# A change to a kernel

A Trainium2 kernel in Tile. Each change is traced through the code before it is run; then its result is given, and at the end why.

## The inputs

From the reference program:

~~~python
D_MODEL = 1024
BATCH = 1
SEQ = 512
DEPTH = 1
SSD_EXPAND = 2
D_SSD = SSD_EXPAND * D_MODEL
SSD_HEADDIM = 64
SSD_HEADS = D_SSD // SSD_HEADDIM
SSD_GROUPS = 8
SSD_STATE = 128
SSD_CONV = 4
SSD_CHUNK = 128
D_XBC = D_SSD + 2 * SSD_GROUPS * SSD_STATE
POOL_WINDOWS = (2, 4, 8, 16)
POOL_GROUPS = len(POOL_WINDOWS)
D_POOL = D_MODEL
POOL_GDIM = D_POOL // POOL_GROUPS
N_BRANCHES = 2
SPLIT_OFFSETS = (D_SSD, D_SSD + D_XBC, D_SSD + D_XBC + SSD_HEADS, D_SSD + D_XBC + SSD_HEADS + D_POOL)
D_IN_PROJ = D_SSD + D_XBC + SSD_HEADS + D_POOL + N_BRANCHES * D_MODEL
N_EXPERTS = 64
TOP_K = 8
N_EXPERT_GROUPS = 8
EXPERTS_PER_GROUP = N_EXPERTS // N_EXPERT_GROUPS
TOPK_GROUPS = 4
D_EXPERT = 256
D_SHARED = 256
ROUTED_SCALE = 2.5
MOE_BLOCK = 128
N_ADA = 6
EPS = 1e-6
kernel_name = 'hybrid_ssd_pool_moe_block'
~~~

The reference program's inputs, by name, type and shape:

~~~text
x: float32 [1, 512, 1024]
c: float32 [1, 1024]
w_ada: float32 [1, 1024, 6144]
b_ada: float32 [1, 6144]
norm_mix_g: float32 [1, 1024]
w_in: float32 [1, 1024, 9248]
conv_w: float32 [1, 4, 4096]
conv_b: float32 [1, 4096]
dt_bias: float32 [1, 32]
A_log: float32 [1, 32]
D_skip: float32 [1, 32]
ssd_norm_g: float32 [1, 2048]
pool_w: float32 [1, 4, 256, 256]
pool_scale: float32 [1, 1024]
w_br_ssd: float32 [1, 2048, 1024]
w_br_pool: float32 [1, 1024, 1024]
w_out: float32 [1, 1024, 1024]
norm_ffn_g: float32 [1, 1024]
w_router: float32 [1, 1024, 64]
router_bias: float32 [1, 64]
we_gate: float32 [1, 64, 1024, 256]
we_up: float32 [1, 64, 1024, 256]
we_down: float32 [1, 64, 256, 1024]
ws_gate: float32 [1, 1024, 256]
ws_up: float32 [1, 1024, 256]
ws_down: float32 [1, 256, 1024]
final_norm_g: float32 [1024]
~~~

## The kernel

This version passes the check below.

~~~python
from contextlib import ExitStack
import numpy as np
import concourse.bass as bass
import concourse.bacc as bacc
import concourse.tile as tile
from concourse import mybir
from concourse.bass_utils import run_bass_kernel_spmd
from concourse.masks import make_identity
from concourse._compat import with_exitstack
F32 = mybir.dt.float32
F32R = mybir.dt.float32r
BF16 = mybir.dt.bfloat16
I32 = mybir.dt.int32
AF = mybir.ActivationFunctionType
ALU = mybir.AluOpType
AX = mybir.AxisListType
PSUM = bass.MemoryType.PSUM
DRAM = bass.MemoryType.DRAM
P = 128
T = 512
NT = 4
D = 1024
NK = 8
H = 32
G = 8
E = 64
EPS = 1e-6
OFF_Z, OFF_X, OFF_B, OFF_C, OFF_DT, OFF_XP, OFF_G = 0, 2048, 4096, 5120, 6144, 6176, 7200
WINDOWS = (2, 4, 8, 16)
class Ctx:
    pass
def split(k, raw, h, l):
    nc = k.nc
    nc.scalar.copy(h, raw)
    nc.vector.tensor_sub(l, raw, h.bitcast(F32))
def load_unit(k, pairs, n=2048):
    nc = k.nc
    raw = k.raw.tile([P, 2048], F32, name="raw", tag="raw")[:, :n]
    for view, src in pairs:
        nc.sync.dma_start(view(raw), src)
    h = k.hp.tile([P, 2048], F32R, name="wh", tag="wh")[:, :n]
    l = k.lp.tile([P, 2048], F32R, name="wl", tag="wl")[:, :n]
    split(k, raw, h, l)
    return h, l
def mm3(k, out, sh, sl, mh, ml, first, last):
    nc = k.nc
    nc.tensor.matmul(out, sh, mh, start=first, stop=False)
    nc.tensor.matmul(out, sh, ml, start=False, stop=False)
    nc.tensor.matmul(out, sl, mh, start=False, stop=last)
def rsqrt_mean(k, out, ss, n):
    nc = k.nc
    nc.gpsimd.tensor_scalar(out, ss, 1.0 / n, EPS, op0=ALU.mult, op1=ALU.add)
    nc.gpsimd.tensor_tensor(out, out, k.mhalf[:, :out.shape[1]], op=ALU.pow)
def constants(k):
    nc, cp, a = k.nc, k.const, k.a
    k.ident = cp.tile([P, P], F32, name="ident")
    make_identity(nc, k.ident)
    k.ones = cp.tile([P, P], F32, name="ones")
    nc.vector.memset(k.ones, 1.0)
    k.mhalf = cp.tile([P, NT], F32, name="mhalf")
    nc.vector.memset(k.mhalf, -0.5)
    k.triU = cp.tile([P, P], F32, name="triU")
    nc.gpsimd.affine_select(k.triU, k.ones, pattern=[[1, P]], compare_op=ALU.is_ge, fill=0.0, base=0, channel_multiplier=-1)
    k.sufL = cp.tile([P, P], F32, name="sufL")
    nc.gpsimd.affine_select(k.sufL, k.ones, pattern=[[-1, P]], compare_op=ALU.is_gt, fill=0.0, base=0, channel_multiplier=1)
    k.sufR = cp.tile([P, P], F32R, name="sufR")
    nc.vector.tensor_copy(k.sufR, k.sufL)
    k.cw = cp.tile([P, 128], F32, name="cw")
    k.cb = cp.tile([P, 32], F32, name="cb")
    k.ng = cp.tile([P, 16], F32, name="ng")
    k.psc = cp.tile([P, 8], F32, name="psc")
    with nc.allow_non_contiguous_dma(reason="small per-channel parameters"):
        nc.gpsimd.dma_start(k.ng.rearrange("p (g j) -> p g j", j=2), a.ssd_norm_g[0].rearrange("(g p j) -> p g j", g=G, j=2))
        nc.gpsimd.dma_start(k.psc.rearrange("p (g j) -> p g j", j=2), a.pool_scale[0].rearrange("(g p j) -> p g j", g=4, j=2))
    rec = cp.tile([P, 16], F32, name="rec")
    nc.gpsimd.iota(rec, pattern=[[1, 16]], base=1, channel_multiplier=0, allow_small_or_imprecise_dtypes=True)
    k.rec = cp.tile([P, 16], F32, name="recip")
    nc.vector.reciprocal(k.rec, rec)
    def rowb(src, n, name):
        t = cp.tile([P, n], F32, name=name)
        nc.gpsimd.dma_start(t, src.partition_broadcast(P))
        return t
    k.g1 = cp.tile([P, 8], F32, name="g1")
    with nc.allow_non_contiguous_dma(reason="small per-channel parameters"):
        nc.gpsimd.dma_start(k.g1, a.b_ada[0, 2048:3072].rearrange("(b p) -> p b", p=P))
    k.dtb = rowb(a.dt_bias[0], H, "dtb")
    k.negA = rowb(a.A_log[0], H, "negA")
    k.dsk = rowb(a.D_skip[0], H, "dsk")
def conv_params(k, pool, ps):
    nc, a = k.nc, k.a
    cwr = pool.tile([P, P], F32, name="cwr")
    nc.gpsimd.dma_start(cwr, a.conv_w[0].rearrange("j (b p) -> (j b) p", p=P))
    t = ps.tile([P, 512], F32, name="tr", tag="tr")
    nc.tensor.transpose(t[:, :P], cwr, k.ident)
    nc.vector.tensor_copy(k.cw, t[:, :P])
    cbr = pool.tile([32, P], F32, name="cbr")
    nc.gpsimd.dma_start(cbr, a.conv_b[0].rearrange("(b p) -> b p", p=P))
    t = ps.tile([P, 512], F32, name="tr", tag="tr")
    nc.tensor.transpose(t[:, :32], cbr, k.ident[:32, :32])
    nc.vector.tensor_copy(k.cb, t[:, :32])
def ada_acc(k, acc, u):
    nc = k.nc
    w = k.raw.tile([P, 2048], F32, name="raw", tag="raw")
    wv = w.rearrange("p (k f) -> p k f", k=NK)
    nc.sync.dma_start(wv, k.a.w_ada[0].rearrange("(p k) f -> p k f", k=NK)[:, :, u * 256:(u + 1) * 256])
    nc.vector.tensor_scalar(acc, wv[:, 0, :], k.cact[:, 0:1], None, op0=ALU.mult)
    for i in range(1, NK):
        nc.vector.scalar_tensor_tensor(acc, wv[:, i, :], k.cact[:, i:i + 1], acc, op0=ALU.mult, op1=ALU.add)
def ada_row(k, u):
    nc, pool = k.nc, k.wk
    acc = pool.tile([P, 256], F32, name="adacc")
    ada_acc(k, acc, u)
    if u < 12:
        ps = k.tr.tile([P, 512], F32, name="tr", tag="tr")
        for i in range(2):
            nc.tensor.matmul(ps[:, i:i + 1], acc[:, i * P:(i + 1) * P], k.ones[:, 0:1], start=True, stop=True)
        c = slice((u - 8) * 2, (u - 8) * 2 + 2)
        nc.vector.tensor_add(k.g1[:, c], ps[:, :2], k.g1[:, c])
        return
    br = pool.tile([1, 256], F32, name="adab")
    nc.gpsimd.dma_start(br, k.a.b_ada[:, u * 256:(u + 1) * 256])
    ps = k.tr.tile([P, 512], F32, name="tr", tag="tr")
    nc.tensor.matmul(ps[0:1, :256], k.ones[:, 0:1], acc, start=True, stop=True)
    row = pool.tile([1, 256], F32, name="adar")
    nc.vector.tensor_add(row, ps[0:1, :256], br)
    nc.gpsimd.dma_start(k.modrow[:, (u - 8) * 256:(u - 7) * 256], row)
def z_tile(k, t, h, l, zs, n):
    nc = k.nc
    ps = k.mm.tile([P, 512], F32, name="mm", tag="mm")
    ts_ = slice(t * P, (t + 1) * P)
    for kk in range(NK):
        mm3(k, ps[:, :n], k.uh[:, kk, ts_], k.ul[:, kk, ts_], h[:, kk, :], l[:, kk, :], kk == 0, kk == NK - 1)
    nc.scalar.activation(zs[:, t, :], ps[:, :256], AF.Silu)
    if n > 256:
        nc.vector.tensor_add(k.dt[:, t, :], ps[:, 256:288], k.dtb)
def prologue(k, pool):
    nc, a = k.nc, k.a
    cin = pool.tile([P, NK], F32, name="cin")
    nc.sync.dma_start(cin, a.c[0].rearrange("(p k) -> p k", k=NK))
    k.cact = k.const.tile([P, NK], F32, name="cact")
    nc.scalar.activation(k.cact, cin, AF.Silu)
    bcol = pool.tile([P, 16], F32, name="bcol")
    nc.gpsimd.dma_start(bcol.rearrange("p (s k) -> p s k", s=2), a.b_ada[0, :2048].rearrange("(s p k) -> p s k", s=2, k=NK))
    gcol = pool.tile([P, NK], F32, name="gcol")
    nc.gpsimd.dma_start(gcol, a.norm_mix_g[0].rearrange("(p k) -> p k", k=NK))
    xs = []
    for t in range(NT):
        x = pool.tile([P, D], F32, name="xin", bufs=4)
        nc.scalar.dma_start(x, a.x[0, t * P:(t + 1) * P, :])
        xs.append(x)
    constants(k)
    conv_params(k, pool, k.tr)
    ss = pool.tile([P, NT], F32, name="pss")
    inv = pool.tile([P, NT], F32, name="pinv")
    xT = pool.tile([P, NK, T], F32, name="xT")
    sq = pool.tile([P, D], F32, name="psq")
    for t in range(NT):
        nc.scalar.activation(sq, xs[t], AF.Square, accum_out=ss[:, t:t + 1])
        rsqrt_mean(k, inv[:, t:t + 1], ss[:, t:t + 1], D)
        nc.vector.tensor_scalar(xs[t], xs[t], inv[:, t:t + 1], None, op0=ALU.mult)
        xv = xs[t].rearrange("p (q k) -> p k q", k=NK)
        for hf in range(2):
            ps = k.tr.tile([P, 512], F32, name="tr", tag="tr")
            for q in range(4):
                nc.tensor.transpose(ps[:, q * P:(q + 1) * P], xv[:, hf * 4 + q, :], k.ident)
            nc.scalar.copy(xT[:, hf * 4:hf * 4 + 4, t * P:(t + 1) * P], ps.rearrange("p (q t) -> p q t", q=4))
    acc = pool.tile([P, 2048], F32, name="pacc")
    for u in range(8):
        ada_acc(k, acc[:, u * 256:(u + 1) * 256], u)
    cols = k.tr.tile([P, 512], F32, name="tr", tag="tr")
    accv = acc.rearrange("p (s q k) -> p s k q", s=2, k=NK)
    for s in range(2):
        for kk in range(NK):
            nc.tensor.matmul(cols[:, s * NK + kk:s * NK + kk + 1], accv[:, s, kk, :], k.ones[:, 0:1], start=True, stop=True)
    mod = pool.tile([P, 16], F32, name="modc")
    nc.vector.tensor_add(mod, cols[:, :16], bcol)
    acol = pool.tile([P, NK], F32, name="acol")
    nc.vector.scalar_tensor_tensor(acol, mod[:, 8:16], 1.0, gcol, op0=ALU.add, op1=ALU.mult)
    for kk in range(NK):
        uf = pool.tile([P, T], F32, name="uf", bufs=2)
        nc.vector.tensor_scalar(uf, xT[:, kk, :], acol[:, kk:kk + 1], mod[:, kk:kk + 1], op0=ALU.mult, op1=ALU.add)
        split(k, uf, k.uh[:, kk, :], k.ul[:, kk, :])
    z0 = pool.tile([P, NK, 288], F32, name="z0")
    wv = a.w_in[0].rearrange("(p k) f -> p k f", k=NK)
    nc.sync.dma_start(z0[:, :, 0:256], wv[:, :, OFF_Z:OFF_Z + 256])
    nc.sync.dma_start(z0[:, :, 256:288], wv[:, :, OFF_DT:OFF_DT + H])
    z0h = pool.tile([P, NK, 288], F32R, name="z0h")
    z0l = pool.tile([P, NK, 288], F32R, name="z0l")
    split(k, z0, z0h, z0l)
    k.zs0 = k.zp.tile([P, NT, 256], F32, name="zs", tag="zs")
    for t in range(NT):
        z_tile(k, t, z0h, z0l, k.zs0, 288)
    n = NT * H
    v = k.dt.rearrange("p t h -> p (t h)")
    e = pool.tile([P, n], F32, name="spe")
    nc.vector.scalar_tensor_tensor(e, v, -1.0, v, op0=ALU.mult, op1=ALU.min)
    nc.scalar.activation(e, e, AF.Exp)
    w = pool.tile([P, n], F32, name="spw")
    nc.vector.tensor_scalar(w, e, 2.0, None, op0=ALU.add)
    nc.vector.reciprocal(w, w)
    nc.vector.tensor_mul(w, w, e)
    w2 = pool.tile([P, n], F32, name="spw2")
    nc.vector.tensor_mul(w2, w, w)
    s = pool.tile([P, n], F32, name="sps")
    nc.vector.tensor_scalar(s, w2, 2.0 / 17, 2.0 / 15, op0=ALU.mult, op1=ALU.add)
    for d in (13, 11, 9, 7, 5, 3, 1):
        nc.vector.tensor_mul(s, s, w2)
        nc.vector.tensor_scalar(s, s, 2.0 / d, None, op0=ALU.add)
    nc.vector.tensor_mul(s, s, w)
    nc.vector.scalar_tensor_tensor(v, v, 0.0, s, op0=ALU.max, op1=ALU.add)
    nc.scalar.activation(k.negA, k.negA, AF.Exp)
    av = pool.tile([P, NT, H], F32, name="av")
    nc.vector.scalar_tensor_tensor(av, k.dt, -1.0, k.negA[:, None, :].to_broadcast([P, NT, H]), op0=ALU.mult, op1=ALU.mult)
    avr = pool.tile([P, NT, H], F32R, name="avr")
    nc.vector.tensor_copy(avr, av)
    nc.vector.tensor_copy(k.ah, avr.bitcast(F32))
    nc.vector.tensor_sub(k.al, av, k.ah)
    ps = k.tr.tile([P, 512], F32, name="tr", tag="tr")
    af = av.rearrange("p t h -> p (t h)")
    for i, (m, o) in enumerate(((k.triU, k.ecs), (k.sufL, k.dec), (k.ones, k.cdec))):
        nc.tensor.matmul(ps[:, i * n:(i + 1) * n], m, af, start=True, stop=True)
        nc.scalar.activation(o.rearrange("p t h -> p (t h)"), ps[:, i * n:(i + 1) * n], AF.Exp)
def conv_block(k, ps, blk, out):
    nc = k.nc
    cv = k.wk.tile([P, T], F32, name="cv", bufs=2)
    nc.scalar.activation(cv, ps, AF.Identity, bias=k.cb[:, blk:blk + 1], scale=k.cw[:, 96 + blk:97 + blk])
    for sft in (1, 2, 3):
        j = 3 - sft
        nc.vector.scalar_tensor_tensor(cv[:, sft:], ps[:, :T - sft], k.cw[:, j * 32 + blk:j * 32 + blk + 1], cv[:, sft:],
                                       op0=ALU.mult, op1=ALU.add)
    nc.scalar.activation(out, cv, AF.Silu)
def project_T(k, wh, wl, sl):
    ps = k.mm.tile([P, 512], F32, name="mm", tag="mm")
    for kk in range(NK):
        mm3(k, ps, wh[:, kk, sl], wl[:, kk, sl], k.uh[:, kk, :], k.ul[:, kk, :], kk == 0, kk == NK - 1)
    return ps
def w_in_unit(k, c0):
    wv = k.a.w_in[0].rearrange("(p k) f -> p k f", k=NK)
    v3 = lambda t: t.rearrange("p (k f) -> p k f", k=NK)
    h, l = load_unit(k, [(v3, wv[:, :, c0:c0 + 256])])
    return v3(h), v3(l)
def w_in_unit2(k, c0, c1):
    wv = k.a.w_in[0].rearrange("(p k) f -> p k f", k=NK)
    v3 = lambda t: t.rearrange("p (k f) -> p k f", k=NK)
    h, l = load_unit(k, [(lambda t: v3(t)[:, :, 0:128], wv[:, :, c0:c0 + 128]),
                         (lambda t: v3(t)[:, :, 128:256], wv[:, :, c1:c1 + 128])])
    return v3(h), v3(l)
def branch_out(k, wrows, yh, yl, acc, first):
    nc = k.nc
    vj = lambda t: t.rearrange("p (j d) -> p j d", j=2)
    wh, wl = load_unit(k, [(vj, wrows.rearrange("(p j) d -> p j d", j=2))])
    wh, wl = vj(wh), vj(wl)
    for db in range(8):
        ps = k.mm.tile([P, 512], F32, name="mm", tag="mm")
        for j in range(2):
            sl = slice(db * P, (db + 1) * P)
            mm3(k, ps, wh[:, j, sl], wl[:, j, sl], yh[:, j, :], yl[:, j, :], j == 0, j == 1)
        if first:
            nc.scalar.copy(acc[:, db, :], ps)
        else:
            nc.vector.tensor_add(acc[:, db, :], acc[:, db, :], ps)
        if db % 2 == 1:
            yield
def ssd_project(k, g, r):
    nc, wk = k.nc, k.wk
    xh, xl = w_in_unit(k, OFF_X + g * 256)
    bh, bl = w_in_unit2(k, OFF_B + g * 128, OFF_C + g * 128)
    r.xsT = wk.tile([P, 2, T], F32, name="xsT", bufs=2)
    for m in range(2):
        conv_block(k, project_T(k, xh, xl, slice(m * P, (m + 1) * P)), 2 * g + m, r.xsT[:, m, :])
        yield
    r.BT = wk.tile([P, T], F32, name="BT", bufs=2)
    r.CT = wk.tile([P, T], F32, name="CT", bufs=2)
    conv_block(k, project_T(k, bh, bl, slice(0, P)), 16 + g, r.BT)
    yield
    conv_block(k, project_T(k, bh, bl, slice(P, 2 * P)), 24 + g, r.CT)
    yield
    if g == 0:
        r.zs = k.zs0
    else:
        zh, zl = w_in_unit(k, OFF_Z + g * 256)
        r.zs = k.zp.tile([P, NT, 256], F32, name="zs", tag="zs")
        for t in range(NT):
            z_tile(k, t, zh, zl, r.zs, 256)
            if t % 2 == 1:
                yield
def ssd_scan(k, g, r):
    nc, wk = k.nc, k.wk
    h4 = slice(4 * g, 4 * g + 4)
    xsT, BT, CT, zs = r.xsT, r.BT, r.CT, r.zs
    xsr = wk.tile([P, NT, 4, 64], F32, name="xsr")
    xdt = wk.tile([P, NT, 4, 64], F32, name="xdt")
    xdec = wk.tile([P, 3, 4, 64], F32, name="xdec")
    for hf in range(2):
        ps = k.tr.tile([P, 512], F32, name="tr", tag="tr")
        for q in range(2):
            t = hf * 2 + q
            for m in range(2):
                nc.tensor.transpose(ps[:, q * 256 + m * P:q * 256 + (m + 1) * P], xsT[:, m, t * P:(t + 1) * P], k.ident)
        pv = ps.rearrange("p (t h d) -> p t h d", t=2, h=4)
        th = slice(hf * 2, hf * 2 + 2)
        nc.vector.tensor_mul(xdt[:, th], pv, k.dt[:, th, h4, None].to_broadcast([P, 2, 4, 64]))
        nc.scalar.copy(xsr[:, th], pv)
    nc.gpsimd.tensor_mul(xdec, xdt[:, 0:3], k.dec[:, 0:3, h4, None].to_broadcast([P, 3, 4, 64]))
    nc.gpsimd.tensor_mul(xsr, xsr, k.dsk[:, None, h4, None].to_broadcast([P, NT, 4, 64]))
    yield
    Bt = wk.tile([P, 3, P], F32, name="Bt")
    ps = k.tr.tile([P, 512], F32, name="tr", tag="tr")
    for c in range(3):
        nc.tensor.transpose(ps[:, c * P:(c + 1) * P], BT[:, c * P:(c + 1) * P], k.ident)
    nc.scalar.copy(Bt.rearrange("p c n -> p (c n)"), ps[:, :3 * P])
    cbm = wk.tile([P, NT, P], F32, name="cbm")
    ps = k.tr.tile([P, 512], F32, name="tr", tag="tr")
    for c in range(NT):
        nc.tensor.matmul(ps[:, c * P:(c + 1) * P], BT[:, c * P:(c + 1) * P], CT[:, c * P:(c + 1) * P], start=True, stop=True)
    nc.vector.tensor_mul(cbm, ps.rearrange("p (c l) -> p c l", c=NT), k.triU[:, None, :].to_broadcast([P, NT, P]))
    yield
    Lts = []
    tri = k.triU[:, None, :].to_broadcast([P, 4, P])
    def decay(c):
        mh = wk.tile([P, 4, P], F32R, name="movh", bufs=1)
        ml = wk.tile([P, 4, P], F32R, name="movl", bufs=1)
        nc.vector.tensor_mul(mh, tri, k.ah[:, c, h4, None].to_broadcast([P, 4, P]))
        nc.vector.tensor_mul(ml, tri, k.al[:, c, h4, None].to_broadcast([P, 4, P]))
        ps = k.sd.tile([P, 512], F32, name="sd", tag="sd")
        nc.tensor.matmul(ps, k.sufR, mh.rearrange("p h l -> p (h l)"), start=True, stop=False)
        nc.tensor.matmul(ps, k.sufR, ml.rearrange("p h l -> p (h l)"), start=False, stop=True)
        Lt = wk.tile([P, 4, P], F32, name="Lt", bufs=2)
        nc.scalar.activation(Lt.rearrange("p h l -> p (h l)"), ps, AF.Exp)
        nc.vector.tensor_mul(Lt, Lt, cbm[:, c, None, :].to_broadcast([P, 4, P]))
        Lts.append(Lt)
    prev = [None] * NT
    def state(c):
        st = k.sd.tile([P, 512], F32, name="sd", tag="sd")
        nc.tensor.matmul(st[:, :256], Bt[:, c, :], xdec[:, c].rearrange("p h d -> p (h d)"), start=True, stop=True)
        pr = wk.tile([P, 4, 64], F32, name="prev", bufs=2)
        sv = st[:, :256].rearrange("p (h d) -> p h d", h=4)
        if c == 0:
            nc.vector.tensor_copy(pr, sv)
        else:
            nc.vector.tensor_mul(pr, prev[c], k.cdec[:, c, h4, None].to_broadcast([P, 4, 64]))
            nc.vector.tensor_add(pr, pr, sv)
        prev[c + 1] = pr
    y = wk.tile([P, NT, 4, 64], F32, name="y")
    ss = wk.tile([P, NT], F32, name="yss", bufs=2)
    inv = wk.tile([P, NT], F32, name="yinv", bufs=2)
    def out(c):
        Lt = Lts[c]
        yd = k.sd.tile([P, 512], F32, name="sd", tag="sd")
        for h in range(4):
            nc.tensor.matmul(yd[:, h * 64:(h + 1) * 64], Lt[:, h, :], xdt[:, c, h, :], start=True, stop=True)
        if c > 0:
            nc.tensor.matmul(yd[:, 256:512], CT[:, c * P:(c + 1) * P], prev[c].rearrange("p h d -> p (h d)"), start=True, stop=True)
        ydv = yd.rearrange("p (o h d) -> p o h d", o=2, h=4)
        nc.vector.tensor_add(y[:, c], xsr[:, c], ydv[:, 0])
        if c > 0:
            yo = wk.tile([P, 4, 64], F32, name="yo", bufs=2)
            nc.vector.tensor_mul(yo, ydv[:, 1], k.ecs[:, c, h4, None].to_broadcast([P, 4, 64]))
            nc.vector.tensor_add(y[:, c], y[:, c], yo)
        yc = y[:, c].rearrange("p h d -> p (h d)")
        nc.vector.tensor_mul(yc, yc, zs[:, c, :])
        sq = wk.tile([P, 256], F32, name="ysq", tag="xpad")
        nc.scalar.activation(sq, yc, AF.Square, accum_out=ss[:, c:c + 1])
    decay(0)
    yield
    decay(1)
    state(0)
    yield
    out(0)
    state(1)
    yield
    out(1)
    decay(2)
    state(2)
    yield
    decay(3)
    yield
    out(2)
    yield
    out(3)
    rsqrt_mean(k, inv, ss, 256)
    for c in range(NT):
        yc = y[:, c].rearrange("p h d -> p (h d)")
        nc.vector.tensor_scalar(yc, yc, inv[:, c:c + 1], None, op0=ALU.mult)
    yield
    r.yh = wk.tile([P, 2, T], F32R, name="yTh")
    r.yl = wk.tile([P, 2, T], F32R, name="yTl")
    yv = y.rearrange("p c h (d j) -> p c j (h d)", j=2)
    for j in range(2):
        ps = k.tr.tile([P, 512], F32, name="tr", tag="tr")
        for c in range(NT):
            nc.tensor.transpose(ps[:, c * P:(c + 1) * P], yv[:, c, j, :], k.ident)
        gcol = k.ng[:, 2 * g + j:2 * g + j + 1]
        nc.scalar.activation(r.yh[:, j, :], ps, AF.Copy, scale=gcol)
        nc.vector.scalar_tensor_tensor(r.yl[:, j, :], ps, gcol, r.yh[:, j, :].bitcast(F32), op0=ALU.mult, op1=ALU.subtract)
def pool_group(k, gi):
    nc, a, wk = k.nc, k.a, k.wk
    w = WINDOWS[gi]
    xh, xl = w_in_unit(k, OFF_XP + gi * 256)
    ph = wk.tile([P, 2, T], F32R, name="plh")
    pl = wk.tile([P, 2, T], F32R, name="pll")
    for m in range(2):
        ps = project_T(k, xh, xl, slice(m * P, (m + 1) * P))
        xp = wk.tile([P, 16 + T], F32, name="xpad")
        nc.gpsimd.memset(xp[:, :16], 0.0)
        nc.scalar.copy(xp[:, 16:], ps)
        s = wk.tile([P, 16 + T], F32, name="pls", tag="cv", bufs=2)
        s2 = wk.tile([P, 16 + T], F32, name="pls2", tag="cv", bufs=2)
        cur, step, lo = xp, 1, 0
        for dst in (s, s2, s, s2)[:gi + 1]:
            lo += step
            nc.vector.tensor_add(dst[:, lo:], cur[:, lo:], cur[:, lo - step:16 + T - step])
            cur, step = dst, step * 2
        nc.vector.tensor_mul(cur[:, 16:16 + w - 1], cur[:, 16:16 + w - 1], k.rec[:, :w - 1])
        nc.vector.tensor_scalar(cur[:, 15 + w:], cur[:, 15 + w:], 1.0 / w, None, op0=ALU.mult)
        nc.vector.tensor_sub(cur[:, 16:], cur[:, 16:], xp[:, 16:])
        split(k, cur[:, 16:], ph[:, m, :], pl[:, m, :])
        yield
    vm = lambda t: t.rearrange("p (m d) -> p m d", m=2)
    wh, wl = load_unit(k, [(vm, a.pool_w[0, gi].rearrange("(m p) d -> p m d", p=P))], 512)
    whv = wh.rearrange("p (m q j) -> p m j q", m=2, j=2)
    wlv = wl.rearrange("p (m q j) -> p m j q", m=2, j=2)
    yh = wk.tile([P, 2, T], F32R, name="pTh")
    yl = wk.tile([P, 2, T], F32R, name="pTl")
    yield
    for j in range(2):
        ps = k.mm.tile([P, 512], F32, name="mm", tag="mm")
        for m in range(2):
            mm3(k, ps, whv[:, m, j, :], wlv[:, m, j, :], ph[:, m, :], pl[:, m, :], m == 0, m == 1)
        scol = k.psc[:, 2 * gi + j:2 * gi + j + 1]
        nc.scalar.activation(yh[:, j, :], ps, AF.Copy, scale=scol)
        nc.vector.scalar_tensor_tensor(yl[:, j, :], ps, scol, yh[:, j, :].bitcast(F32), op0=ALU.mult, op1=ALU.subtract)
    yield
    yield from branch_out(k, a.w_br_pool[0, gi * 256:(gi + 1) * 256, :], yh, yl, k.yp, gi == 0)
def weave(dense, thin, ratio):
    dense, n = iter(dense), 0
    for _ in dense:
        n += 1
        if n >= ratio:
            n -= ratio
            next(thin, None)
    for _ in thin:
        pass
def mixer(k):
    a = k.a
    rs = [Ctx() for _ in range(G)]
    def dense(g):
        if g + 1 < G:
            yield from ssd_project(k, g + 1, rs[g + 1])
        if g > 0:
            yield from branch_out(k, a.w_br_ssd[0, (g - 1) * 256:g * 256, :], rs[g - 1].yh, rs[g - 1].yl, k.ys, g == 1)
        ada_row(k, 8 + 2 * g)
        ada_row(k, 9 + 2 * g)
        if g % 2 == 1:
            yield from pool_group(k, g // 2)
    for _ in ssd_project(k, 0, rs[0]):
        pass
    for g in range(G):
        weave(dense(g), ssd_scan(k, g, rs[g]), 1)
    for _ in branch_out(k, a.w_br_ssd[0, 7 * 256:, :], rs[7].yh, rs[7].yl, k.ys, False):
        pass
def merge(k, mg):
    nc = k.nc
    mh = mg.tile([P, NK, T], F32R, name="mh")
    ml = mg.tile([P, NK, T], F32R, name="ml")
    for i in range(4):
        sh, sl = w_in_unit(k, OFF_G + i * 256)
        qh, ql = w_in_unit(k, OFF_G + D + i * 256)
        for m in range(2):
            db = 2 * i + m
            gs = mg.tile([P, T], F32, name="gs", bufs=2)
            gp = mg.tile([P, T], F32, name="gp", bufs=2)
            nc.scalar.activation(gs, project_T(k, sh, sl, slice(m * P, (m + 1) * P)), AF.Sigmoid)
            nc.scalar.activation(gp, project_T(k, qh, ql, slice(m * P, (m + 1) * P)), AF.Sigmoid)
            nc.vector.tensor_mul(gs, gs, k.ys[:, db, :])
            nc.vector.tensor_mul(gp, gp, k.yp[:, db, :])
            nc.vector.tensor_add(gs, gs, gp)
            split(k, gs, mh[:, db, :], ml[:, db, :])
    return mh, ml
def mix_out(k, mg, mh, ml):
    nc, a = k.nc, k.a
    nc.gpsimd.dma_start(k.hs, a.x[0].rearrange("(t p) d -> p t d", p=P))
    wv = a.w_out[0].rearrange("(j p) f -> p j f", p=P)
    v3 = lambda t: t.rearrange("p (j f) -> p j f", j=NK)
    for i in range(4):
        wh, wl = load_unit(k, [(v3, wv[:, :, i * 256:(i + 1) * 256])])
        wh, wl = v3(wh), v3(wl)
        for m in range(2):
            db = 2 * i + m
            ps = k.mm.tile([P, 512], F32, name="mm", tag="mm")
            sl = slice(m * P, (m + 1) * P)
            for j in range(NK):
                mm3(k, ps, wh[:, j, sl], wl[:, j, sl], mh[:, j, :], ml[:, j, :], j == 0, j == NK - 1)
            mx = mg.tile([P, T], F32, name="mx", tag="gs", bufs=2)
            nc.scalar.activation(mx, ps, AF.Copy, scale=k.g1[:, db:db + 1])
            pt = k.tr.tile([P, 512], F32, name="tr", tag="tr")
            for t in range(NT):
                nc.tensor.transpose(pt[:, t * P:(t + 1) * P], mx[:, t * P:(t + 1) * P], k.ident)
            hv = k.hs[:, :, db * P:(db + 1) * P]
            nc.vector.tensor_add(hv, hv, pt.rearrange("p (t d) -> p t d", t=NT))
def rowb(k, pool, src, name):
    t = pool.tile([P, D], F32, name=name)
    k.nc.gpsimd.dma_start(t, src.partition_broadcast(P))
    return t
def ffn_rows(k, fp, tmp):
    nc, a = k.nc, k.a
    k.sh2 = rowb(k, fp, k.modrow[0, D:2 * D], "sh2")
    k.a2 = rowb(k, fp, k.modrow[0, 2 * D:3 * D], "a2")
    gf = rowb(k, tmp, a.norm_ffn_g[0], "gf")
    nc.vector.scalar_tensor_tensor(k.a2, k.a2, 1.0, gf, op0=ALU.add, op1=ALU.mult)
    k.wr = fp.tile([P, NK, E], F32, name="wr")
    nc.gpsimd.dma_start(k.wr, a.w_router[0].rearrange("(p k) e -> p k e", k=NK))
    k.rb = fp.tile([P, E], F32, name="rb")
    nc.gpsimd.dma_start(k.rb, a.router_bias[0].partition_broadcast(P))
def ffn_norm(k, sp):
    nc = k.nc
    ss = sp.tile([P, NT], F32, name="fss")
    inv = sp.tile([P, NT], F32, name="finv")
    lg = k.ix.tile([P, NT, E], F32, name="lg", tag="ix")
    for t in range(NT):
        sq = sp.tile([P, D], F32, name="fsq", tag="uf2")
        nc.scalar.activation(sq, k.hs[:, t, :], AF.Square, accum_out=ss[:, t:t + 1])
    rsqrt_mean(k, inv, ss, D)
    for t in range(NT):
        u2 = sp.tile([P, D], F32, name="u2", bufs=2)
        nc.vector.scalar_tensor_tensor(u2, k.hs[:, t, :], inv[:, t:t + 1], k.a2, op0=ALU.mult, op1=ALU.mult)
        nc.vector.tensor_add(u2, u2, k.sh2)
        nc.sync.dma_start(k.u2d[t * P:(t + 1) * P, :], u2)
        uf = sp.tile([P, NK, P], F32, name="uf2")
        ts_ = slice(t * P, (t + 1) * P)
        turn(k, u2, (k.u2h[:, :, ts_], k.u2l[:, :, ts_]), uf)
        for kk in range(NK):
            nc.tensor.matmul(lg[:, t, :], uf[:, kk, :], k.wr[:, kk, :], start=kk == 0, stop=kk == NK - 1)
    return lg
def route(k, rp, lg):
    nc, a, mp = k.nc, k.a, k.keep
    sc = rp.tile([P, NT, E], F32, name="sc")
    nc.scalar.activation(sc, lg, AF.Sigmoid)
    ch = rp.tile([P, NT, E], F32, name="ch")
    nc.vector.tensor_add(ch, sc, k.rb[:, None, :].to_broadcast([P, NT, E]))
    top = rp.tile([P, NT * 8, 8], F32, name="top")
    chg = ch.rearrange("p t (g j) -> p (t g) j", j=8)
    for i in range(NT * 8):
        nc.vector.max(top[:, i, :], chg[:, i, :])
    gs = rp.tile([P, NT, 8], F32, name="gsc")
    nc.vector.tensor_add(gs.rearrange("p t g -> p (t g)"), top[:, :, 0], top[:, :, 1])
    low = rp.tile([P, 8, 8], F32, name="low")
    nc.gpsimd.memset(low, 1.0)
    nc.gpsimd.affine_select(low, low, pattern=[[1, 8], [-1, 8]], compare_op=ALU.is_gt, fill=0.0, base=0, channel_multiplier=0)
    gt = rp.tile([P, NT, 8, 8], F32, name="gt")
    eq = rp.tile([P, NT, 8, 8], F32, name="eq")
    other = gs[:, :, None, :].to_broadcast([P, NT, 8, 8])
    mine = gs[:, :, :, None].to_broadcast([P, NT, 8, 8])
    nc.vector.tensor_tensor(gt, other, mine, op=ALU.is_gt)
    nc.vector.tensor_tensor(eq, other, mine, op=ALU.is_equal)
    nc.vector.tensor_mul(eq, eq, low[:, None, :, :].to_broadcast([P, NT, 8, 8]))
    nc.vector.tensor_add(gt, gt, eq)
    rank = rp.tile([P, NT * 8], F32, name="rank")
    nc.vector.tensor_reduce(rank, gt.rearrange("p t g j -> p (t g) j"), axis=AX.X, op=ALU.add)
    gm = rp.tile([P, NT * 8], F32, name="gm")
    nc.vector.tensor_scalar(gm, rank, 4.0, None, op0=ALU.is_lt)
    pen = rp.tile([P, NT * 8], F32, name="pen")
    nc.vector.tensor_scalar(pen, gm, -1.0, 3.0e38, op0=ALU.add, op1=ALU.mult)
    nc.vector.tensor_mul(chg, chg, gm[:, :, None].to_broadcast([P, NT * 8, 8]))
    nc.vector.tensor_add(chg, chg, pen[:, :, None].to_broadcast([P, NT * 8, 8]))
    rep = rp.tile([P, NT, E], F32, name="rep")
    best = rp.tile([P, NT, 8], F32, name="best")
    for t in range(NT):
        nc.vector.max(best[:, t, :], ch[:, t, :])
        nc.vector.match_replace(rep[:, t, :], best[:, t, :], ch[:, t, :], -3.3e38)
    sel = rp.tile([P, NT, E], F32, name="sel")
    nc.vector.tensor_tensor(sel, rep, ch, op=ALU.is_lt)
    selb = rp.tile([P, NT, E], BF16, name="selb")
    nc.vector.tensor_copy(selb, sel)
    pos = k.ix.tile([P, NT + 1, E], F32, name="pos", tag="ix")
    onesb = rp.tile([P, P], BF16, name="onesb")
    nc.vector.memset(onesb, 1.0)
    befb = rp.tile([P, P], BF16, name="befb")
    nc.vector.tensor_sub(befb, k.triU, k.ident)
    for t in range(NT):
        for q in range(t):
            nc.tensor.matmul(pos[:, t, :], onesb, selb[:, q, :], start=q == 0, stop=False)
        nc.tensor.matmul(pos[:, t, :], befb, selb[:, t, :], start=t == 0, stop=True)
    for q in range(NT):
        nc.tensor.matmul(pos[:, NT, :], onesb, selb[:, q, :], start=q == 0, stop=q == NT - 1)
    k.posm = mp.tile([P, NT, E], F32, name="posm")
    nc.vector.scalar_tensor_tensor(k.posm, pos[:, 0:NT, :], 1.0, sel, op0=ALU.add, op1=ALU.mult)
    nc.vector.tensor_scalar(k.posm, k.posm, -1.0, None, op0=ALU.add)
    cnt = rp.tile([P, E], F32, name="cnt")
    nc.vector.tensor_copy(cnt, pos[:, NT, :])
    k.over = mp.tile([P, E], I32, name="over")
    nc.vector.tensor_scalar(k.over, cnt, float(P), None, op0=ALU.is_gt)
    k.under = mp.tile([P, E], I32, name="under")
    nc.vector.tensor_scalar(k.under, cnt, float(P), None, op0=ALU.is_le)
    k.half = mp.tile([P, E], I32, name="half")
    nc.vector.tensor_scalar(k.half, cnt, 64.0, None, op0=ALU.is_le)
    cm = rp.tile([P, 1], F32, name="cm")
    nc.vector.tensor_reduce(cm, cnt, axis=AX.X, op=ALU.max)
    k.rare = mp.tile([P, 1], I32, name="rare")
    nc.vector.tensor_scalar(k.rare, cm, 2.0 * P, None, op0=ALU.is_gt)
    w = k.wn = mp.tile([P, NT, E], F32, name="wts")
    nc.vector.tensor_mul(w, sc, sel)
    ws = rp.tile([P, NT], F32, name="wsum")
    nc.vector.tensor_reduce(ws, w, axis=AX.X, op=ALU.add)
    nc.vector.reciprocal(ws, ws)
    nc.vector.tensor_mul(w, w, ws[:, :, None].to_broadcast([P, NT, E]))
    nc.vector.tensor_scalar(w, w, 2.5, None, op0=ALU.mult)
    pc = rp.tile([P, 1], F32, name="pc")
    nc.gpsimd.iota(pc, pattern=[[0, 1]], base=0, channel_multiplier=1, allow_small_or_imprecise_dtypes=True)
    k.V = mp.tile([P, NT, E, 5], BF16, name="V")
    nc.vector.tensor_copy(k.V[:, :, :, 0], pc[:, :, None].to_broadcast([P, NT, E]))
    for t in range(NT):
        nc.gpsimd.memset(k.V[:, t, :, 1], float(128 * t - 4096))
    split_bf16(k, rp, w, [k.V[:, :, :, 2 + i] for i in range(3)])
def split_bf16(k, pool, x, parts):
    nc = k.nc
    rest = pool.tile(list(x.shape), F32, name="rest")
    for i, o in enumerate(parts):
        nc.vector.tensor_copy(o, x)
        if i < 2:
            nc.vector.tensor_sub(rest, x, o)
            x = rest
def slot_onehot(k, pm, nb):
    oh = k.wp.tile([P, NT, nb, P], BF16, name="oh", bufs=2)
    for t in range(NT):
        k.nc.vector.tensor_scalar(oh[:, t], k.iota[:, :nb, :], pm[:, t:t + 1], None, op0=ALU.is_equal)
    return oh
def slot_rows(k, oh, vv, nb):
    nc, wp = k.nc, k.wp
    ps = k.ix.tile([P, nb, 8], F32, name="ixp", tag="ix")
    for b in range(nb):
        for t in range(NT):
            nc.tensor.matmul(ps[:, b, 0:5], oh[:, t, b, :], vv[:, t, :], start=t == 0, stop=t == NT - 1)
    fx = wp.tile([P, nb, 8], F32, name="fx", bufs=2)
    nc.vector.tensor_copy(fx[:, :, 0:5], ps[:, :, 0:5])
    idx = wp.tile([P, nb], I32, name="idx", bufs=6)
    nc.vector.scalar_tensor_tensor(idx, fx[:, :, 0], 4096.0, fx[:, :, 1], op0=ALU.add, op1=ALU.add)
    wt = wp.tile([P, nb], F32, name="wt", bufs=6)
    nc.vector.tensor_reduce(wt, fx[:, :, 2:5], axis=AX.X, op=ALU.add)
    return idx, wt
def gather(k, idx, b, xg, n=P):
    k.nc.gpsimd.indirect_dma_start(out=xg[:n], out_offset=None, in_=k.u2d, bounds_check=T - 1, oob_is_err=False,
                                   in_offset=bass.IndirectOffsetOnAxis(ap=idx[0][:n, b:b + 1], axis=0))
    return xg
def turn(k, src, x, full=None):
    nc = k.nc
    xv = src.rearrange("p (q k) -> p k q", k=NK)
    for hf in range(2):
        ps = k.xt.tile([P, 512], F32, name="xt", tag="xt")
        for q in range(4):
            nc.tensor.transpose(ps[:, q * P:(q + 1) * P], xv[:, hf * 4 + q, :], k.ident)
        ks = slice(hf * 4, hf * 4 + 4)
        pv = ps.rearrange("p (q t) -> p q t", q=4)
        if full is not None:
            nc.scalar.copy(full[:, ks, :], pv)
        nc.scalar.copy(x[0][:, ks, :], pv)
        nc.vector.tensor_sub(x[1][:, ks, :], pv, x[0][:, ks, :].bitcast(F32))
    return x
def split_pair(hp, lp):
    return (hp.tile([P, 2048], F32R, name="wh", tag="wh"), lp.tile([P, 2048], F32R, name="wl", tag="wl"))
class Unit:
    def __init__(self, k):
        ring = k.raws
        self.raw = ring[k.nu % len(ring)].tile([P, 2048], F32, name="raw", tag="raw")
        k.nu += 1
    def split(self, k, pair):
        self.h, self.l = pair
        split(k, self.raw, *pair)
def load_gu(k, gate, up):
    gv, uv = (w.rearrange("(p k) f -> p k f", k=NK) for w in (gate, up))
    units = []
    for hf in range(2):
        unit = Unit(k)
        rv = unit.raw.rearrange("p (k s f) -> p k s f", k=4, s=2)
        k.nc.sync.dma_start(rv[:, :, 0, :], gv[:, hf * 4:hf * 4 + 4, :])
        k.nc.sync.dma_start(rv[:, :, 1, :], uv[:, hf * 4:hf * 4 + 4, :])
        units.append(unit)
    return units
def load_down(k, down):
    unit = Unit(k)
    k.nc.sync.dma_start(unit.raw.rearrange("p (j d) -> p j d", j=2), down.rearrange("(p j) d -> p j d", j=2))
    return unit
def gate_up_mm(k, x, units, ps=None, halves=(0, 1)):
    xh, xl = x
    if ps is None:
        ps = k.gu.tile([P, 512], F32, name="gu", tag="gu")
    for hf in halves:
        h, l = units[hf].h, units[hf].l
        for q in range(4):
            kk = hf * 4 + q
            sl = slice(q * 512, q * 512 + 512)
            mm3(k, ps, xh[:, kk, :], xl[:, kk, :], h[:, sl], l[:, sl], kk == 0, kk == NK - 1)
    return ps
def gate_act(k, ps):
    nc = k.nc
    hid = k.wp.tile([P, 256], F32, name="hid", bufs=3)
    nc.scalar.activation(hid, ps[:, :256], AF.Silu)
    nc.vector.tensor_mul(hid, hid, ps[:, 256:])
    return hid
def down_in(k, hid, hx):
    nc = k.nc
    hv = hid.rearrange("p (q j) -> p j q", j=2)
    ps = k.ht.tile([P, 2, P], F32, name="ht", tag="ht")
    for j in range(2):
        nc.tensor.transpose(ps[:, j, :], hv[:, j, :], k.ident)
    nc.scalar.copy(hx[0], ps)
    nc.vector.tensor_sub(hx[1], ps, hx[0].bitcast(F32))
    return hx
def down_half(k, hx, unit, n):
    hh, hl = hx
    wh, wl = unit.h, unit.l
    ps = k.yo.tile([P, 512], F32, name="yo", tag="yo")
    for j in range(2):
        sl = slice(j * D + n * 512, j * D + n * 512 + 512)
        mm3(k, ps, hh[:, j, :], hl[:, j, :], wh[:, sl], wl[:, sl], j == 0, j == 1)
    return ps
def down(k, hx, unit, n, y, w=None):
    ps = down_half(k, hx, unit, n)
    o = y[:, n * 512:(n + 1) * 512]
    if w is None:
        k.nc.scalar.copy(o, ps)
    else:
        k.nc.scalar.activation(o, ps, AF.Copy, scale=w)
def scatter(k, idx, b, y, n=P):
    k.nc.gpsimd.indirect_dma_start(out=k.Y, out_offset=bass.IndirectOffsetOnAxis(ap=idx[0][:n, b:b + 1], axis=0), in_=y[:n],
                                   in_offset=None, bounds_check=T - 1, oob_is_err=False, compute_op=ALU.add)
def whole_block(k, xg, idx, b, gu, dn, xT, hx):
    hid = gate_act(k, gate_up_mm(k, turn(k, xg, xT), gu))
    down_in(k, hid, hx)
    for n in range(2):
        down(k, hx, dn, n, k.yl[0], idx[1][:, b:b + 1])
    scatter(k, idx, b, k.yl[0])
def shared_expert(k, sp, gu, dn):
    nc = k.nc
    x = [tuple(u[:, :, t * P:(t + 1) * P] for u in (k.u2h, k.u2l)) for t in range(NT)]
    ps = [(k.gu if t < 2 else k.yo).tile([P, 512], F32, name="gus", tag="gu" if t < 2 else "yo") for t in range(NT)]
    for t in range(NT):
        gate_up_mm(k, x[t], gu, ps[t], (0,))
    dn.split(k, split_pair(k.hp, k.lp))
    hx = [tuple(u[:, 0:2, t * P:(t + 1) * P] for u in (k.u2h, k.u2l)) for t in range(NT)]
    for t in range(NT):
        gate_up_mm(k, x[t], gu, ps[t], (1,))
        if t > 0:
            down_in(k, hid, hx[t - 1])
        hid = gate_act(k, ps[t])
    down_in(k, hid, hx[NT - 1])
    for t in range(NT):
        y = k.yl[t % 2]
        for n in range(2):
            down(k, hx[t], dn, n, y)
        nc.sync.dma_start(k.Y[t * P:(t + 1) * P, :], y)
def experts(k, shared):
    nc, tc, a = k.nc, k.tc, k.a
    ET = mybir.EngineType
    idx, xg, gu, dn, oh, flags = {}, {}, {}, {}, {}, {}
    def load(e):
        if e < E:
            gu[e] = load_gu(k, a.we_gate[0, e], a.we_up[0, e])
            dn[e] = load_down(k, a.we_down[0, e])
    def onehot(e):
        if e < E:
            oh[e] = slot_onehot(k, k.posm[:, :, e], 2)
    def index(e):
        if e < E:
            idx[e] = slot_rows(k, oh.pop(e), k.V[:, :, e, :], 2)
    def flag(e, name, engines):
        if (e, name) not in flags:
            flags[e, name] = nc.values_load(getattr(k, name)[0:1, e:e + 1], min_val=0, max_val=1, engines=engines)
        return flags[e, name]
    def fetch(e):
        if e < E:
            xg[e] = k.xg[e % 2]
            with tc.If(flag(e, "half", (ET.Pool,))) as small:
                gather(k, idx[e], 0, xg[e], 64)
            with small.Else():
                gather(k, idx[e], 0, xg[e])
    def fetch_over(e):
        if e < E:
            with tc.If(flag(e, "over", (ET.Pool,))):
                gather(k, idx[e], 1, k.xg[2 + e % 2])
    load(0)
    for e in range(3):
        onehot(e)
        index(e)
    gather(k, idx[0], 0, k.xg[0])
    gather(k, idx[1], 0, k.xg[1])
    xg[0], xg[1] = k.xg[0], k.xg[1]
    shared()
    onehot(3)
    gu[0][0].split(k, k.gu0w[0])
    gu[0][1].split(k, k.gu1w)
    load(1)
    turn(k, xg[0], k.xT[0])
    def scatters(e, first):
        if e >= 0 and first:
            with tc.If(flag(e, "half", (ET.Pool,))) as small:
                scatter(k, idx[e], 0, k.yl[e % 2], 64)
            with small.Else():
                scatter(k, idx[e], 0, k.yl[e % 2])
        elif e >= 0:
            with tc.If(flags[e, "over"]):
                scatter(k, idx[e], 1, k.yl[e % 2])
    with tc.manual_schedule():
        fetch_over(0)
        fetch_over(1)
        for e in range(E):
            more = e + 1 < E
            xT, xnext = k.xT[e % 2], k.xT[(e + 1) % 2]
            hx, hlast = k.hx[e % 2], k.hx[(e + 1) % 2]
            fetch(e + 2)
            def last_down(n):
                if e > 0:
                    down(k, hlast, dn[e - 1], n, k.yl[(e + 1) % 2], idx[e - 1][1][:, 0:1])
            def splits():
                if more:
                    gu[e + 1][0].split(k, k.gu0w[(e + 1) % 2])
                dn[e].split(k, k.dnw[e % 2])
            with tc.If(flag(e, "under", (ET.PE, ET.Activation, ET.DVE))) as big:
                g0 = gate_up_mm(k, xT, gu[e])
                splits()
                hid = gate_act(k, g0)
                if more:
                    turn(k, xg[e + 1], xnext)
                    gu[e + 1][1].split(k, k.gu1w)
                last_down(0)
                last_down(1)
                down_in(k, hid, hx)
            with big.Else():
                turn(k, k.xg[2 + e % 2], xnext)
                g0 = gate_up_mm(k, xT, gu[e])
                splits()
                hid = gate_act(k, g0)
                g1 = gate_up_mm(k, xnext, gu[e])
                hid1 = gate_act(k, g1)
                down_in(k, hid, hx)
                if more:
                    turn(k, xg[e + 1], xnext)
                last_down(0)
                down_in(k, hid1, k.hx[2])
                last_down(1)
                if more:
                    gu[e + 1][1].split(k, k.gu1w)
                for n in range(2):
                    down(k, k.hx[2], dn[e], n, k.yl[e % 2], idx[e][1][:, 1:2])
            fetch_over(e + 2)
            scatters(e - 1, True)
            scatters(e, False)
            load(e + 2)
            index(e + 3)
            onehot(e + 4)
        e = E - 1
        for n in range(2):
            down(k, k.hx[e % 2], dn[e], n, k.yl[e % 2], idx[e][1][:, 0:1])
        scatters(e, True)
def rare_blocks(k):
    nc, tc, a = k.nc, k.tc, k.a
    r = nc.values_load(k.rare[0:1, 0:1], min_val=0, max_val=1)
    with tc.If(r):
        with nc.allow_non_contiguous_dma(reason="positions by expert, in the rare case"):
            for t in range(NT):
                nc.gpsimd.dma_start(k.pmd[:, :, t].rearrange("e p -> p e"), k.posm[:, t, :])
                nc.gpsimd.dma_start(k.pmd[:, :, NT + t].rearrange("e p -> p e"), k.wn[:, t, :])
        with tc.For_i(0, E, 1) as e:
            es = bass.ds(e, 1)
            gu = load_gu(k, a.we_gate[0, es].rearrange("o d f -> (o d) f"), a.we_up[0, es].rearrange("o d f -> (o d) f"))
            dn = load_down(k, a.we_down[0, es].rearrange("o d f -> (o d) f"))
            for u, pair in zip(gu + [dn], (k.gu0w[0], k.gu1w, k.dnw[0])):
                u.split(k, pair)
            pk = k.wp.tile([P, 2 * NT], F32, name="pk")
            nc.sync.dma_start(pk, k.pmd[es].rearrange("o p t -> (o p) t"))
            vv = k.wp.tile([P, NT, 5], BF16, name="vv")
            nc.vector.tensor_copy(vv[:, :, 0:2], k.V[:, :, 0, 0:2])
            split_bf16(k, k.wp, pk[:, NT:], [vv[:, :, 2 + i] for i in range(3)])
            for b in (2, 3):
                pm = k.wp.tile([P, NT], F32, name="pmb", bufs=2)
                nc.vector.tensor_scalar(pm, pk[:, :NT], -128.0 * b, None, op0=ALU.add)
                idx = slot_rows(k, slot_onehot(k, pm, 1), vv, 1)
                whole_block(k, gather(k, idx, 0, k.xg[3]), idx, 0, gu, dn, k.xT[0], k.hx[0])
def finish(k, fp, out):
    nc, a = k.nc, k.a
    g2 = rowb(k, fp, k.modrow[0, 3 * D:4 * D], "g2f")
    gf = rowb(k, fp, a.final_norm_g, "gfin")
    ss = fp.tile([P, NT], F32, name="oss")
    inv = fp.tile([P, NT], F32, name="oinv")
    for t in range(NT):
        acc = fp.tile([P, D], F32, name="oacc", bufs=4)
        nc.sync.dma_start(acc, k.Y[t * P:(t + 1) * P, :])
        nc.vector.tensor_mul(acc, acc, g2)
        nc.vector.tensor_add(acc, acc, k.hs[:, t, :])
        o = fp.tile([P, D], F32, name="oo", bufs=2)
        nc.scalar.activation(o, acc, AF.Square, accum_out=ss[:, t:t + 1])
        rsqrt_mean(k, inv[:, t:t + 1], ss[:, t:t + 1], D)
        nc.vector.scalar_tensor_tensor(o, acc, inv[:, t:t + 1], gf, op0=ALU.mult, op1=ALU.mult)
        nc.scalar.dma_start(out[0, t * P:(t + 1) * P, :], o)
@with_exitstack
def block_kernel(ctx, tc, a, out):
    nc = tc.nc
    k = Ctx()
    k.nc, k.tc, k.a = nc, tc, a
    ent = ctx.enter_context
    dram = ent(tc.tile_pool(name="dram", bufs=1, space=DRAM))
    k.modrow = dram.tile([1, 4096], F32, name="modrow")
    k.u2d = dram.tile([T, D], F32, name="u2d")
    k.Y = dram.tile([T, D], F32, name="Y")
    k.pmd = dram.tile([E, P, 2 * NT], F32, name="pmd")
    k.const = ent(tc.tile_pool(name="const", bufs=1))
    k.raw = ent(tc.tile_pool(name="raw", bufs=2))
    k.hp = ent(tc.tile_pool(name="hp", bufs=2))
    k.lp = ent(tc.tile_pool(name="lp", bufs=2))
    with ExitStack() as p1:
        k.mm = p1.enter_context(tc.tile_pool(name="mm", bufs=3, space=PSUM))
        k.tr = p1.enter_context(tc.tile_pool(name="tr", bufs=2, space=PSUM))
        k.sd = p1.enter_context(tc.tile_pool(name="sd", bufs=3, space=PSUM))
        for n in ("dt", "ah", "al", "ecs", "dec", "cdec"):
            setattr(k, n, k.const.tile([P, NT, H], F32, name="c_" + n))
        up = p1.enter_context(tc.tile_pool(name="up", bufs=1))
        k.uh = up.tile([P, NK, T], F32R, name="uh")
        k.ul = up.tile([P, NK, T], F32R, name="ul")
        k.wkstack = ExitStack()
        k.zp = k.wkstack.enter_context(tc.tile_pool(name="zp", bufs=2, side="right"))
        with tc.tile_pool(name="pro", bufs=1) as pro:
            prologue(k, pro)
        accp = p1.enter_context(tc.tile_pool(name="accp", bufs=1))
        k.ys = accp.tile([P, NK, T], F32, name="ys")
        k.yp = accp.tile([P, NK, T], F32, name="yp")
        k.wk = k.wkstack.enter_context(tc.tile_pool(name="wk", bufs=1))
        mixer(k)
        k.wkstack.close()
        hsp = ent(tc.tile_pool(name="hsp", bufs=1, side="right"))
        k.hs = hsp.tile([P, NT, D], F32, name="hs")
        k.keep = ent(tc.tile_pool(name="keep", bufs=1, side="right"))
        fr = ExitStack()
        frp = fr.enter_context(tc.tile_pool(name="frp", bufs=1, side="right"))
        with tc.tile_pool(name="mg", bufs=1) as mg:
            ffn_rows(k, frp, mg)
            mh, ml = merge(k, mg)
            mix_out(k, mg, mh, ml)
    k.xt = ent(tc.tile_pool(name="xt", bufs=2, space=PSUM))
    k.gu = ent(tc.tile_pool(name="gu", bufs=2, space=PSUM))
    k.ht = ent(tc.tile_pool(name="ht", bufs=1, space=PSUM))
    k.yo = ent(tc.tile_pool(name="yo", bufs=2, space=PSUM))
    k.ix = ent(tc.tile_pool(name="ix", bufs=1, space=PSUM))
    with ExitStack() as p2:
        raw2 = p2.enter_context(tc.tile_pool(name="raw2", bufs=2))
        k.wp = p2.enter_context(tc.tile_pool(name="wp", bufs=1))
        k.raws = [k.raw, k.raw, raw2, raw2]
        k.nu = 0
        iot = k.wp.tile([P, 2, P], F32, name="iotaf")
        nc.gpsimd.iota(iot, pattern=[[P, 2], [1, P]], base=0, channel_multiplier=0, allow_small_or_imprecise_dtypes=True)
        k.iota = k.keep.tile([P, 2, P], BF16, name="iota")
        nc.vector.tensor_copy(k.iota, iot)
        k.xg = [k.wp.tile([P, D], F32, name=f"xg{i}") for i in range(4)]
        for t in k.xg:
            nc.gpsimd.memset(t, 0.0)
        k.yl = [k.wp.tile([P, D], F32, name=f"yl{i}") for i in range(2)]
        k.xT = [tuple(k.wp.tile([P, NK, P], F32R, name=f"x{n}{i}") for n in "hl") for i in range(2)]
        k.hx = [tuple(k.wp.tile([P, 2, P], F32R, name=f"h{n}{i}") for n in "hl") for i in range(3)]
        spx = ExitStack()
        sp = spx.enter_context(tc.tile_pool(name="sp", bufs=1))
        k.u2h = sp.tile([P, NK, T], F32R, name="u2h")
        k.u2l = sp.tile([P, NK, T], F32R, name="u2l")
        sgu = load_gu(k, a.ws_gate[0], a.ws_up[0])
        sdn = load_down(k, a.ws_down[0])
        for u in sgu:
            u.split(k, split_pair(k.hp, k.lp))
        with tc.tile_pool(name="fnp", bufs=1) as fnp:
            lg = ffn_norm(k, fnp)
        rp = spx.enter_context(tc.tile_pool(name="rp", bufs=1))
        route(k, rp, lg)
        def shared():
            shared_expert(k, rp, sgu, sdn)
            spx.close()
            fr.close()
            hp2 = p2.enter_context(tc.tile_pool(name="hp2", bufs=3))
            lp2 = p2.enter_context(tc.tile_pool(name="lp2", bufs=3))
            k.dnw = [split_pair(k.hp, k.lp) for _ in range(2)]
            k.gu0w = [split_pair(hp2, lp2) for _ in range(2)]
            k.gu1w = split_pair(hp2, lp2)
        experts(k, shared)
        rare_blocks(k)
    with tc.tile_pool(name="fp", bufs=1) as fp:
        finish(k, fp, out)
def kernel(**inputs):
    nc = bacc.Bacc("TRN2", target_bir_lowering=False, num_devices=1)
    a, arrays = Ctx(), {}
    for name, value in inputs.items():
        value = np.asarray(value)
        t = nc.dram_tensor(f"in_{name}_dram", value.shape, mybir.dt.from_np(value.dtype), kind="ExternalInput")
        setattr(a, name, t.ap())
        arrays[f"in_{name}_dram"] = value
    out = nc.dram_tensor("out_0_dram", inputs["x"].shape, F32, kind="ExternalOutput").ap()
    with tile.TileContext(nc) as tc:
        block_kernel(tc, a, out)
    nc.finalize()
    return run_bass_kernel_spmd(nc, [arrays], core_ids=[0]).results[0]["out_0_dram"]
~~~

## The check

Each version is built for the chip and then run in the instruction-level simulator with its race detector on. The run must end, and the outputs must be finite and agree with the reference within bounds. A version can fail by a data race, a semaphore race, a deadlock, NaN or inf, wrong values, a read of memory that it has not written, or a refusal by the build. The simulator fills memory that was never written with NaN and refuses most reads of bytes that still belong to an earlier tile. Tile gives a tile its slot at its first write; tiles of one tag take their slots in the order in which the code first writes them, while other ready work may be reordered; a deadlock over slots is found when the kernel is built.

## Change 1, to the kernel above

~~~diff
--- before.py
+++ after.py
@@ -52,14 +52,14 @@
     nc.gpsimd.tensor_scalar(out, ss, 1.0 / n, EPS, op0=ALU.mult, op1=ALU.add)
     nc.gpsimd.tensor_tensor(out, out, k.mhalf[:, :out.shape[1]], op=ALU.pow)
 def constants(k):
-    nc, cp, a = k.nc, k.const, k.a
-    k.ident = cp.tile([P, P], F32, name="ident")
+    nc, cp, a = k.nc, k.c1, k.a
+    k.ident = k.const.tile([P, P], F32, name="ident")
     make_identity(nc, k.ident)
     k.ones = cp.tile([P, P], F32, name="ones")
     nc.vector.memset(k.ones, 1.0)
-    k.mhalf = cp.tile([P, NT], F32, name="mhalf")
+    k.mhalf = k.const.tile([P, NT], F32, name="mhalf")
     nc.vector.memset(k.mhalf, -0.5)
-    k.triU = cp.tile([P, P], F32, name="triU")
+    k.triU = k.const.tile([P, P], F32, name="triU")
     nc.gpsimd.affine_select(k.triU, k.ones, pattern=[[1, P]], compare_op=ALU.is_ge, fill=0.0, base=0, channel_multiplier=-1)
     k.sufL = cp.tile([P, P], F32, name="sufL")
     nc.gpsimd.affine_select(k.sufL, k.ones, pattern=[[-1, P]], compare_op=ALU.is_gt, fill=0.0, base=0, channel_multiplier=1)
@@ -137,7 +137,7 @@
     nc, a = k.nc, k.a
     cin = pool.tile([P, NK], F32, name="cin")
     nc.sync.dma_start(cin, a.c[0].rearrange("(p k) -> p k", k=NK))
-    k.cact = k.const.tile([P, NK], F32, name="cact")
+    k.cact = k.c1.tile([P, NK], F32, name="cact")
     nc.scalar.activation(k.cact, cin, AF.Silu)
     bcol = pool.tile([P, 16], F32, name="bcol")
     nc.gpsimd.dma_start(bcol.rearrange("p (s k) -> p s k", s=2), a.b_ada[0, :2048].rearrange("(s p k) -> p s k", s=2, k=NK))
@@ -911,8 +911,9 @@
         k.mm = p1.enter_context(tc.tile_pool(name="mm", bufs=3, space=PSUM))
         k.tr = p1.enter_context(tc.tile_pool(name="tr", bufs=2, space=PSUM))
         k.sd = p1.enter_context(tc.tile_pool(name="sd", bufs=3, space=PSUM))
+        k.c1 = p1.enter_context(tc.tile_pool(name="c1", bufs=1))
         for n in ("dt", "ah", "al", "ecs", "dec", "cdec"):
-            setattr(k, n, k.const.tile([P, NT, H], F32, name="c_" + n))
+            setattr(k, n, k.c1.tile([P, NT, H], F32, name="c_" + n))
         up = p1.enter_context(tc.tile_pool(name="up", bufs=1))
         k.uh = up.tile([P, NK, T], F32R, name="uh")
         k.ul = up.tile([P, NK, T], F32R, name="ul")
@@ -973,6 +974,8 @@
             fr.close()
             hp2 = p2.enter_context(tc.tile_pool(name="hp2", bufs=3))
             lp2 = p2.enter_context(tc.tile_pool(name="lp2", bufs=3))
+            raw3 = p2.enter_context(tc.tile_pool(name="raw3", bufs=2))
+            k.raws += [raw3] * 2
             k.dnw = [split_pair(k.hp, k.lp) for _ in range(2)]
             k.gu0w = [split_pair(hp2, lp2) for _ in range(2)]
             k.gu1w = split_pair(hp2, lp2)
~~~

### Trace

1. The diff, hunk by hunk.
- `constants`: `cp` becomes `k.c1`. `ident`, `mhalf` and `triU` stay in `k.const`; `ones`, `sufL`, `sufR`, `cw`, `cb`, `ng`, `psc`, `rec`, `recip`, `g1`, `dtb`, `negA` and `dsk` move.
- `prologue`: `cact` moves to `k.c1`.
- `block_kernel`: the new pool `c1` is entered on `p1`, before `up`; the six `c_` tiles move into it.
- `shared()`: the new pool `raw3` has two slots of 8192 bytes, and `k.raws += [raw3] * 2` makes the ring six entries long.

2. Is any moved constant used after `p1` closes?
- `ones` is read in `constants`, `ada_row` and `prologue`. `route` builds its own `onesb`.
- `sufL`, `sufR`, `cw`, `cb`, `ng`, `psc`, `rec`, `dtb`, `negA`, `dsk`, `cact` and the `c_` tiles are read only in `prologue` and under `mixer`.
- `g1` is last read in `mix_out`, which stands inside `with ExitStack() as p1`.
- Later code needs `k.mhalf` (`rsqrt_mean` in `ffn_norm` and `finish`), `k.triU` and `k.ident` (`befb`, `turn`). All three stay in `k.const`.

The names resolve too: `k.c1` is set before `prologue(k, pro)` runs. This move is sound.

3. Is the pool nesting sound? `c1` is entered after the PSUM pools and before `up`, and `p1` unwinds in reverse. `wk` and `zp` leave through `k.wkstack.close()` before that. The stack order holds.

4. Does the space fit? Expert-phase bytes per partition:
- `const`: 512 + 512 + 32 = 1056.
- `raw`, `hp`, `lp`: 3 × 16384 = 49152.
- `hs`: 16384.
- `keep`: posm 1024, over/under/half 768, rare 32, wts 1024, V 2560, iota 512, in all 5920.
- `raw2`: 16384.
- `wp`: iotaf 1024, xg 16384, yl 8192, xT 16384, hx 6144, oh 4096, fx 128, idx and wt 384, hid 3072, and pk, vv, pmb, rest 192, in all 56000.
- `hp2` and `lp2`: 49152.
- `raw3`: 16384.

The sum is 210432. The Trainium skill's SBUF page gives about 208 KiB usable, so about 2,400 bytes remain. The mixer phase is a second witness:
- const 1056, c1 5920, raw/hp/lp 49152, up and accp 65536, zp 8192.
- `wk` is 81728.

That makes 211584, the same bytes as before the change, which the passing version already held. The larger figure fits, so 210432 fits.

5. Which slots do the raw units take? `Unit.__init__` uses `ring[k.nu % len(ring)]`, and `k.nu` keeps running when the ring length changes.

Ring of four, `[raw, raw, raw2, raw2]`:
- nu 0 and 1: `sgu`, in `raw`.
- nu 2: `sdn`, in `raw2`.
- `load(0)` runs before `shared()`. nu 3: gu[0][0], in `raw2`; nu 4: gu[0][1], in `raw`; nu 5: dn[0], in `raw`.

Now `shared()` appends, and the length is six. `load(1)` follows:
- nu 6, 6 % 6 = 0: gu[1][0], in `raw`.
- nu 7, 7 % 6 = 1: gu[1][1], in `raw`.
- nu 8, 8 % 6 = 2: dn[1], in `raw2`.

Under the old length nu 6 and 7 went to `raw2` and nu 8 to `raw`.

6. Are two slots of `raw` free for nu 6 and 7? They hold gu[0][1] and dn[0].
- gu[0][1] is read by `gu[0][1].split(k, k.gu1w)`, just before `load(1)`. Its slot frees, and gu[1][0] takes it.
- dn[0] is read only by `dn[e].split(k, k.dnw[e % 2])` in `splits()`, called in both branches of `tc.If(flag(e, "under", ...))` at e = 0. Until then its slot is taken.
- So the first write of gu[1][1], the `dma_start` in `load_gu`, must wait for dn[0]'s release, whose last accessors lie inside that If/Else at e = 0.

7. Can that wait be met? The same construct reads gu[1][1]: the first branch has `gu[e + 1][1].split(k, k.gu1w)` after `turn(k, xg[e + 1], xnext)`, and the Else has it before its final `down` calls. At e = 0, `more` is true, so both read nu 7.

In plain engine order dn[0].split stands ahead of gu[1][1].split, so a DMA slipped between them could in principle serve. However, an If block is scheduled as a discrete unit, and nothing outside may be interleaved with its contents. The DMA of `load(1)` is outside, traced before `tc.manual_schedule()`. The circle is:
- the If/Else at e = 0 needs the data of gu[1][1];
- the DMA of gu[1][1] needs the slot of dn[0];
- the release of dn[0] needs the If/Else at e = 0.

Could gu[1][1] use `raw2` or `raw3` instead? No, `Unit` binds the pool by index. Could dn[0] be split earlier? `shared_expert` splits only `sdn`, and no line before the loop splits dn[0]. The circle stays.

8. Would the old placement have met it? There gu[1][0] and gu[1][1] took `raw2`, whose occupants `sdn` and gu[0][0] were already split, and dn[1] took gu[0][1]'s slot. No unit needed dn[0]'s slot until `load(2)`, after the If of e = 0. The difference comes wholly from the phase of the ring.

9. Remaining places. The later loads would be in step:
- `load(2)`: nu 9 in `raw2`, beside dn[1]; nu 10 and 11 in `raw3`.
- `load(3)`: nu 12 and 13 in `raw`, after gu[1] is split; nu 14 in `raw2`, in the slot of dn[1] or of gu[2][0], both split in the If of e = 1 just before.

A middle trip therefore has its slots. `raw3` is opened after `spx.close()` and `fr.close()`, so its bytes follow released pools. No new operand form appears: DMA writes and the same ScalarE and VectorE reads of SBUF.

10. Weighing. The constant move, nesting and space close. The ring extension changes modulus while gu[0][1] and dn[0] occupy both slots of `raw`, and sends both gate/up units of expert 1 there. The cycle over dn[0]'s slot does not depend on data, and the scheduler should meet it while placing instructions, before any simulation. The remaining doubt is whether a wait could be placed from outside into the conditional. The forecast is a slot deadlock found at build.

Verdict before the run: it deadlocks (chance of passing: 6 in 100).

### Result

The version deadlocked.

~~~text
DeadlockException: Deadlock detected!
Tile raw_6733 (needed by I-6734, InstDMACopy from kernel.py::675) is waiting for a slot of tag 'raw' (without tag= or offset=, a tile's tag is its name) of pool 'raw' (bufs=2); all of that tag's slots are held by raw_6427, raw_6730.
If the tiles on a line above must be live at the same time, raise bufs= for their tag or give some of them another tag.
  line 995, in kernel: with tile.TileContext(nc) as tc:
~~~

## Trying a fix

Steps 6 and 7 found this. The waiting `raw_6733` is gu[1][1], whose load is `I-6734`; the holders `raw_6427` and `raw_6730` are dn[0] and gu[1][0]. Reordering the six-entry ring keeps `raw3` and makes units 6 and 7 start in the free slots of `raw2`.

~~~diff
--- before.py
+++ after.py
@@ -976,5 +976,5 @@
             lp2 = p2.enter_context(tc.tile_pool(name="lp2", bufs=3))
             raw3 = p2.enter_context(tc.tile_pool(name="raw3", bufs=2))
-            k.raws += [raw3] * 2
+            k.raws = [raw2, raw2, raw3, raw3, k.raw, k.raw]
             k.dnw = [split_pair(k.hp, k.lp) for _ in range(2)]
             k.gu0w = [split_pair(hp2, lp2) for _ in range(2)]
~~~

Units 6 and 7 take `raw2`, 8 and 9 take `raw3`, and 10 and 11 return to `raw` after dn[0] is split at e = 0. From then on `load(e + 2)` reuses only slots whose units are split by then. The rare loop starts at unit 195 with released slots. Space stays at 210432 bytes. A hidden fault could lie in the first writes of `raw3` over bytes of closed pools, but their users are all traced earlier. Chance of passing: 92 in 100.

The patched version passed the check.

The run confirms that the reordered ring frees the placement; the patched version was not run on a chip. The patch cures the fault for the check and gives up nothing of the change: `c1`, `raw3` and six entries remain. The placement of units 6 and 7 in `raw2` rests on `k.nu` being 6, a multiple of the new length, when the list is replaced. No other place needs mending. The rare loop's body runs only when `k.rare` is set, and no result shows that it was.

## Why change 1 failed

The rule is that a tile's first write waits for a slot of its tag in its own pool, and that wait cannot be met if no other slot of that tag is free or can come free before the `tc.If`, the slot's release and the tile's reader lie in that one `tc.If`, and the first write stands outside that `tc.If`, which is scheduled as a unit. The slot part comes from the message, the circle from the code.

The old ring of four protected these lines: 6 % 4 = 2 and 7 % 4 = 3 both chose `raw2`, whose occupants were already split.

On a chip. The build stops while the instructions are being ordered, so no program exists and nothing reaches a chip.

The trace in hindsight. The forecast was right. Steps 5 to 7 decided it, and they hold. Recounted: 210432 bytes for the expert phase with about 2,400 left, 211584 for the mixer, 81728 for `wk`, 5920 for `c1`; the sums stand. The patched version keeps `c1` and `raw3` and passes, so the doubts over moved constants, nesting and space are settled for the check. The closing doubt of step 10, whether the wait could be placed into the conditional, is settled by the deadlock. The later slots of step 9, from `load(2)` on under that phase, were not run, since the patched ring places those units elsewhere.

To carry over. When a ring indexed by a running counter modulo its length is lengthened midway, recompute which pool each next tile gets and check that a slot of that pool can be released before the new tile is needed. If the new tile is first written outside a conditional block that reads it, an occupant cannot give up its slot in time if its last read sits in, or has to come after, that block.
